# Splitting the last unit's final three weighted expert rows between TensorE and VectorE before the closing layer norm

A Trainium2 kernel in raw Bass, reviewed for correctness before it was run.

## The reference

~~~python
import math
import jax
import jax.numpy as jnp
from jax import lax
import numpy as np
D_MODEL = 1024
BATCH = 1
SEQ = 256
DEPTH = 1
ATTN_HEADS = 8
HEAD_DIM = 64
ATTN_WIDTH = ATTN_HEADS * HEAD_DIM
IDX_HEADS = 8
IDX_DIM = 32
MAX_TOPK_KEYS = 256
Q_BLOCK = 64
SSD_HEADS = 8
SSD_HEAD_DIM = 64
SSD_WIDTH = SSD_HEADS * SSD_HEAD_DIM
SSD_GROUPS = 2
D_STATE = 128
CONV_WIDTH = 4
CHUNK = 128
MIX_WIDTH = ATTN_WIDTH + SSD_WIDTH
PEER_HEADS = 8
N_KEYS = 128
N_EXPERTS = N_KEYS * N_KEYS
PEER_QUERY_DIM = 256
PEER_HALF = PEER_QUERY_DIM // 2
PEER_SUB_TOPK = 16
PEER_TOPK = 16
TOK_BLOCK = 128
ROPE_THETA = 10000.0
LN_EPS = 1e-5
DEEPNORM_ALPHA = (2 * DEPTH) ** 0.25
DEEPNORM_BETA = (8 * DEPTH) ** -0.25
IN_SIZES = (ATTN_WIDTH, ATTN_WIDTH, ATTN_WIDTH, IDX_HEADS * IDX_DIM, IDX_DIM, IDX_HEADS,
            SSD_WIDTH, SSD_WIDTH + 2 * SSD_GROUPS * D_STATE, SSD_HEADS)
IN_WIDTH = sum(IN_SIZES)
SPLIT_POINTS = tuple(sum(IN_SIZES[:i + 1]) for i in range(len(IN_SIZES) - 1))
XBC_WIDTH = SSD_WIDTH + 2 * SSD_GROUPS * D_STATE
kernel_name = "hymba_dsa_ssd_peer_deepnorm"
def layer_norm(x, g, b):
    xf = x.astype(jnp.float32)
    mu = jnp.mean(xf, -1, keepdims=True)
    var = jnp.mean(jnp.square(xf - mu), -1, keepdims=True)
    y = (xf - mu) * lax.rsqrt(var + LN_EPS)
    return (y * g.astype(jnp.float32) + b.astype(jnp.float32)).astype(x.dtype)
def rope(x, positions):
    d = x.shape[-1]
    inv = ROPE_THETA ** (-jnp.arange(0, d, 2, dtype=jnp.float32) / d)
    ang = positions.astype(jnp.float32)[..., None] * inv
    ang = ang.reshape(ang.shape[:2] + (1,) * (x.ndim - 3) + ang.shape[-1:])
    cos = jnp.cos(ang).astype(x.dtype)
    sin = jnp.sin(ang).astype(x.dtype)
    x1, x2 = x[..., : d // 2], x[..., d // 2:]
    return jnp.concatenate([x1 * cos - x2 * sin, x2 * cos + x1 * sin], axis=-1)
def dsa_attention(q, k, v, iq, ik, iw, positions):
    bsz, seq, _ = q.shape
    q = rope(q.reshape(bsz, seq, ATTN_HEADS, HEAD_DIM), positions)
    k = rope(k.reshape(bsz, seq, ATTN_HEADS, HEAD_DIM), positions)
    v = v.reshape(bsz, seq, ATTN_HEADS, HEAD_DIM)
    iq = rope(iq.reshape(bsz, seq, IDX_HEADS, IDX_DIM), positions)
    ik = rope(ik, positions)
    iw = iw * (IDX_HEADS ** -0.5)
    topk = min(MAX_TOPK_KEYS, seq // 4)
    nb = seq // Q_BLOCK
    key_pos = jnp.arange(seq)
    def blockify(a):
        return a.reshape((bsz, nb, Q_BLOCK) + a.shape[2:]).swapaxes(0, 1)
    def one_block(args):
        qb, iqb, iwb, start = args
        t = start + jnp.arange(Q_BLOCK)
        rel = jax.nn.relu(jnp.einsum('bqhd,bsd->bqhs', iqb, ik) * (IDX_DIM ** -0.5))
        score = jnp.einsum('bqh,bqhs->bqs', iwb, rel).astype(jnp.float32)
        causal = key_pos[None, :] <= t[:, None]
        score = jnp.where(causal[None], score, -jnp.inf)
        _, idx = lax.top_k(score, topk)
        kg = jax.vmap(lambda kb, ib: kb[ib])(k, idx)
        vg = jax.vmap(lambda vb, ib: vb[ib])(v, idx)
        logits = jnp.einsum('bqhd,bqkhd->bqhk', qb, kg).astype(jnp.float32) * (HEAD_DIM ** -0.5)
        valid = idx <= t[None, :, None]
        logits = jnp.where(valid[:, :, None, :], logits, -jnp.inf)
        p = jax.nn.softmax(logits, axis=-1).astype(vg.dtype)
        return jnp.einsum('bqhk,bqkhd->bqhd', p, vg)
    starts = jnp.arange(nb, dtype=jnp.int32) * Q_BLOCK
    out = lax.map(one_block, (blockify(q), blockify(iq), blockify(iw), starts))
    return out.swapaxes(0, 1).reshape(bsz, seq, ATTN_WIDTH)
def segsum(a):
    t = a.shape[-1]
    ac = jnp.cumsum(a, axis=-1)
    seg = ac[..., :, None] - ac[..., None, :]
    mask = jnp.tril(jnp.ones((t, t), dtype=bool))
    return jnp.where(mask, seg, -jnp.inf)
def ssd_scan(xs, dt, a, bm, cm):
    bsz, seq, nh, hp = xs.shape
    nc = seq // CHUNK
    rep = nh // bm.shape[2]
    bm = jnp.repeat(bm, rep, axis=2)
    cm = jnp.repeat(cm, rep, axis=2)
    n = bm.shape[-1]
    xc = (xs * dt[..., None]).reshape(bsz, nc, CHUNK, nh, hp)
    bc = bm.reshape(bsz, nc, CHUNK, nh, n)
    cc = cm.reshape(bsz, nc, CHUNK, nh, n)
    ac = (dt * a).reshape(bsz, nc, CHUNK, nh).transpose(0, 3, 1, 2)
    a_cum = jnp.cumsum(ac, axis=-1)
    decay_in = jnp.exp(segsum(ac))
    cb = jnp.einsum('bclhn,bcshn->bhcls', cc, bc)
    y_diag = jnp.einsum('bhcls,bcshp->bclhp', cb * decay_in, xc)
    decay_to_end = jnp.exp(a_cum[..., -1:] - a_cum).transpose(0, 2, 3, 1)
    states = jnp.einsum('bclhn,bclhp->bchpn', bc, xc * decay_to_end[..., None])
    states = jnp.concatenate([jnp.zeros_like(states[:, :1]), states], axis=1)
    chunk_decay = jnp.exp(segsum(jnp.pad(a_cum[..., -1], ((0, 0), (0, 0), (1, 0)))))
    carried = jnp.einsum('bhzc,bchpn->bzhpn', chunk_decay, states)[:, :-1]
    y_off = jnp.einsum('bclhn,bchpn->bclhp', cc, carried) * jnp.exp(a_cum).transpose(0, 2, 3, 1)[..., None]
    return (y_diag + y_off).reshape(bsz, seq, nh, hp)
def ssd_mixer(z, xbc, dt, conv_w, conv_b, dt_bias, a_log, d_skip, norm_w):
    bsz, seq, _ = z.shape
    xbc = lax.conv_general_dilated(
        xbc, conv_w[:, None, :].astype(xbc.dtype), window_strides=(1,),
        padding=[(CONV_WIDTH - 1, 0)], dimension_numbers=('NWC', 'WIO', 'NWC'),
        feature_group_count=XBC_WIDTH) + conv_b.astype(xbc.dtype)
    xbc = jax.nn.silu(xbc).astype(jnp.float32)
    xs = xbc[..., :SSD_WIDTH].reshape(bsz, seq, SSD_HEADS, SSD_HEAD_DIM)
    bm = xbc[..., SSD_WIDTH:SSD_WIDTH + SSD_GROUPS * D_STATE].reshape(bsz, seq, SSD_GROUPS, D_STATE)
    cm = xbc[..., SSD_WIDTH + SSD_GROUPS * D_STATE:].reshape(bsz, seq, SSD_GROUPS, D_STATE)
    dt = jax.nn.softplus(dt.astype(jnp.float32) + dt_bias.astype(jnp.float32))
    a = -jnp.exp(a_log.astype(jnp.float32))
    y = ssd_scan(xs, dt, a, bm, cm) + xs * d_skip.astype(jnp.float32)[:, None]
    y = y.reshape(bsz, seq, SSD_WIDTH) * jax.nn.silu(z.astype(jnp.float32))
    yg = y.reshape(bsz, seq, SSD_GROUPS, SSD_WIDTH // SSD_GROUPS)
    yg = yg * lax.rsqrt(jnp.mean(jnp.square(yg), -1, keepdims=True) + LN_EPS)
    y = yg.reshape(bsz, seq, SSD_WIDTH) * norm_w.astype(jnp.float32)
    return y.astype(z.dtype)
def token_mix(x, positions, w_in, conv_w, conv_b, dt_bias, a_log, d_skip, norm_w, w_out):
    proj = x @ w_in
    q, k, v, iq, ik, iw, z, xbc, dt = jnp.split(proj, SPLIT_POINTS, axis=-1)
    attn = dsa_attention(q, k, v, iq, ik, iw, positions)
    ssd = ssd_mixer(z, xbc, dt, conv_w, conv_b, dt_bias, a_log, d_skip, norm_w)
    return jnp.concatenate([attn, ssd], axis=-1) @ w_out
def peer(h, wq, k1, k2, u, v):
    bsz, seq, dm = h.shape
    xt = h.reshape(-1, dm)
    ntok = xt.shape[0]
    q = (xt @ wq).reshape(ntok, PEER_HEADS, 2, PEER_HALF)
    s1 = jnp.einsum('nhd,kd->nhk', q[:, :, 0], k1).astype(jnp.float32)
    s2 = jnp.einsum('nhd,kd->nhk', q[:, :, 1], k2).astype(jnp.float32)
    v1, i1 = lax.top_k(s1, PEER_SUB_TOPK)
    v2, i2 = lax.top_k(s2, PEER_SUB_TOPK)
    cand = (v1[..., :, None] + v2[..., None, :]).reshape(ntok, PEER_HEADS, -1)
    cidx = (i1[..., :, None] * N_KEYS + i2[..., None, :]).reshape(ntok, PEER_HEADS, -1)
    best, pos = lax.top_k(cand, PEER_TOPK)
    eidx = jnp.take_along_axis(cidx, pos, axis=-1).reshape(ntok, PEER_HEADS * PEER_TOPK)
    gate = jax.nn.softmax(best, axis=-1).reshape(ntok, PEER_HEADS * PEER_TOPK).astype(h.dtype)
    nb = ntok // TOK_BLOCK
    def one_block(args):
        xb, ib, gb = args
        act = jax.nn.gelu(jnp.einsum('td,tkd->tk', xb, u[ib]), approximate=False) * gb
        return jnp.einsum('tk,tkd->td', act, v[ib])
    out = lax.map(one_block, (xt.reshape(nb, TOK_BLOCK, dm),
                              eidx.reshape(nb, TOK_BLOCK, -1),
                              gate.reshape(nb, TOK_BLOCK, -1)))
    return out.reshape(bsz, seq, dm)
def setup_inputs(seed: int = 0) -> dict:
    key = jax.random.key(seed)
    ks = jax.random.split(key, 20)
    f32 = jnp.float32
    x = jax.random.normal(ks[0], (BATCH, SEQ, D_MODEL), f32)
    positions = jnp.broadcast_to(jnp.arange(SEQ, dtype=jnp.int32), (BATCH, SEQ))
    col_scale = jnp.ones((IN_WIDTH,), f32).at[2 * ATTN_WIDTH:3 * ATTN_WIDTH].set(DEEPNORM_BETA)
    w_in = jax.random.normal(ks[1], (DEPTH, D_MODEL, IN_WIDTH), f32) * (D_MODEL ** -0.5) * col_scale
    conv_w = jax.random.normal(ks[2], (DEPTH, CONV_WIDTH, XBC_WIDTH), f32) * (CONV_WIDTH ** -0.5)
    conv_b = 0.02 * jax.random.normal(ks[3], (DEPTH, XBC_WIDTH), f32)
    dt0 = jnp.exp(jax.random.uniform(ks[4], (DEPTH, SSD_HEADS), f32, math.log(1e-3), math.log(1e-1)))
    dt_bias = dt0 + jnp.log(-jnp.expm1(-dt0))
    a_log = jnp.log(jax.random.uniform(ks[5], (DEPTH, SSD_HEADS), f32, 1.0, 16.0))
    d_skip = 1.0 + 0.1 * jax.random.normal(ks[6], (DEPTH, SSD_HEADS), f32)
    ssm_norm_w = 1.0 + 0.02 * jax.random.normal(ks[7], (DEPTH, SSD_WIDTH), f32)
    w_out = jax.random.normal(ks[8], (DEPTH, MIX_WIDTH, D_MODEL), f32) * (MIX_WIDTH ** -0.5) * DEEPNORM_BETA
    ln1_g = 1.0 + 0.02 * jax.random.normal(ks[9], (DEPTH, D_MODEL), f32)
    ln1_b = 0.02 * jax.random.normal(ks[10], (DEPTH, D_MODEL), f32)
    peer_wq = jax.random.normal(ks[11], (DEPTH, D_MODEL, PEER_HEADS * PEER_QUERY_DIM), f32) * (D_MODEL ** -0.5)
    peer_k1 = jax.random.normal(ks[12], (DEPTH, N_KEYS, PEER_HALF), f32) * (PEER_HALF ** -0.5)
    peer_k2 = jax.random.normal(ks[13], (DEPTH, N_KEYS, PEER_HALF), f32) * (PEER_HALF ** -0.5)
    peer_u = jax.random.normal(ks[14], (DEPTH, N_EXPERTS, D_MODEL), f32) * (D_MODEL ** -0.5)
    peer_v = jax.random.normal(ks[15], (DEPTH, N_EXPERTS, D_MODEL), f32) * DEEPNORM_BETA
    ln2_g = 1.0 + 0.02 * jax.random.normal(ks[16], (DEPTH, D_MODEL), f32)
    ln2_b = 0.02 * jax.random.normal(ks[17], (DEPTH, D_MODEL), f32)
    return {"x": x, "positions": positions, "w_in": w_in, "conv_w": conv_w, "conv_b": conv_b,
            "dt_bias": dt_bias, "a_log": a_log, "d_skip": d_skip, "ssm_norm_w": ssm_norm_w,
            "w_out": w_out, "ln1_g": ln1_g, "ln1_b": ln1_b, "peer_wq": peer_wq,
            "peer_k1": peer_k1, "peer_k2": peer_k2, "peer_u": peer_u, "peer_v": peer_v,
            "ln2_g": ln2_g, "ln2_b": ln2_b}
def reference(x, positions, w_in, conv_w, conv_b, dt_bias, a_log, d_skip, ssm_norm_w,
              w_out, ln1_g, ln1_b, peer_wq, peer_k1, peer_k2, peer_u, peer_v, ln2_g, ln2_b):
    for i in range(DEPTH):
        mix = token_mix(x, positions, w_in[i], conv_w[i], conv_b[i], dt_bias[i], a_log[i],
                        d_skip[i], ssm_norm_w[i], w_out[i])
        x = layer_norm(DEEPNORM_ALPHA * x + mix, ln1_g[i], ln1_b[i])
        ffn = peer(x, peer_wq[i], peer_k1[i], peer_k2[i], peer_u[i], peer_v[i])
        x = layer_norm(DEEPNORM_ALPHA * x + ffn, ln2_g[i], ln2_b[i])
    return x
_drawn_inputs = setup_inputs
def setup_inputs(seed=0):
    import zlib
    import numpy as np
    out = dict(_drawn_inputs(seed))
    spreads = {}
    factors = {}
    for name, (base, spread) in spreads.items():
        noise = np.random.default_rng([zlib.crc32(name.encode()), seed]).standard_normal(out[name].shape)
        drawn = base * np.exp(spread * noise) if base else spread * noise
        out[name] = jnp.asarray(drawn.astype(out[name].dtype))
    for name, factor in factors.items():
        out[name] = (out[name] * factor).astype(out[name].dtype)
    return out
~~~

## The kernel before

This version passed the check below.

Parts that the change does not touch are left out, as marked.

~~~python
from contextlib import ExitStack
import concourse.bass as bass
import numpy as np
from concourse import mybir
P = 128
D_MODEL, SEQ = 1024, 256
TILES = SEQ // P
KT = D_MODEL // P
HEADS, HEAD_DIM = 8, 64
ATTN_WIDTH = HEADS * HEAD_DIM
IDX_HEADS, IDX_DIM = 8, 32
TOPK_KEYS = min(256, SEQ // 4)
SSD_HEADS, SSD_WIDTH, GROUPS, CONV_WIDTH = 8, 512, 2, 4
GROUP_HEADS = SSD_HEADS // GROUPS
IDX_COLS = IDX_HEADS * IDX_DIM + IDX_DIM + IDX_HEADS
XBC_WIDTH = SSD_WIDTH + 2 * GROUPS * P
CT = XBC_WIDTH // P
Q0, K0, V0, I0 = 0, ATTN_WIDTH, 2 * ATTN_WIDTH, 3 * ATTN_WIDTH
Z0 = I0 + IDX_COLS
X0 = Z0 + SSD_WIDTH
DT0 = X0 + XBC_WIDTH
PEER_HEADS, N_KEYS, PEER_TOPK = 8, 128, 16
SIDES = 2 * PEER_HEADS
UNITS = TILES * PEER_HEADS
SLOTS = PEER_TOPK
ROPE_THETA, LN_EPS = 10000.0, 1e-5
ALPHA = 2.0 ** 0.25
TWO_PI = 2.0 * np.pi
TWO_PI_HI = 6.28125
TWO_PI_MID = float(np.float32(np.round((TWO_PI - TWO_PI_HI) * 2.0 ** 20) / 2.0 ** 20))
TWO_PI_LO = float(np.float32(TWO_PI - TWO_PI_HI - TWO_PI_MID))
ROUND_MAGIC = 1.5 * 2.0 ** 23
SIN_LIMIT = 3.1415925
NON_CAUSAL, TAKEN, TAKEN_BELOW, NOT_SELECTED = -3.0e38, -3.4e38, -3.2e38, -1.0e30
HALF_FREQS = HEAD_DIM // 2 + IDX_DIM // 2
PSUM_BANKS = 8
IDX_PARTS = [range(0, 1), range(1, 2), range(2, 4), range(4, 6), range(6, 8)]
WARM_MATMULS = 5
LAST_APART = 3
# ... lines 40 to 76 left out
def build_layer(nc, x, x_columns, positions, row_vectors, w_idx, w_q, w_in, ssm_norm_w,
                w_out, ln1_g, ln1_b, peer_wq, keys_and_taps, expert_uv, ln2_g, ln2_b, out):
    f32, i32, u32 = mybir.dt.float32, mybir.dt.int32, mybir.dt.uint32
    ALU, ACT, AX = mybir.AluOpType, mybir.ActivationFunctionType, mybir.AxisListType
    job_bank, job_use, bank_uses = bank_plan()
    early = first_slots()
    EARLY_UNITS = len(early) // SLOTS
    LOOP_FIRST, LOOP_TURNS = PEER_HEADS + 1, 3
    assert LOOP_FIRST + 2 * LOOP_TURNS == UNITS - 1
    LN2_UNIT = 5
    LATE_QUERIES = {4 * 2 + 1 + n: (n % 2, 4 + n // 2) for n in range(2 * (PEER_HEADS - 4))}
# ... lines 88 to 90 left out
    with ctx:
        def sb(name, words, dtype=f32):
            return ctx.enter_context(nc.sbuf_tensor(name, [P, words], dtype))
        def sem(name):
            return ctx.enter_context(nc.semaphore(name))
        CHUNK, SLOT = KT * 512, 2 * D_MODEL
        arena = sb("arena", SLOTS * SLOT)
        SCRATCH = 0
        def view(tensor, at, *dims):
            size = int(np.prod(dims))
            flat = tensor[:, at:at + size]
# ... lines 102 to 109 left out
        RAW_LEN = SEQ + CONV_WIDTH - 1
# ... lines 111 to 127 left out
        x_t = ctx.enter_context(nc.sbuf_tensor("x_t", [P, KT, SEQ], f32))
        h_t = x_t
        HALF_CHUNK = KT * 256
        mix = sb("mix", 1024 + HALF_CHUNK)
        PEER_QS = 4
# ... lines 133 to 154 left out
        cb_masked = ctx.enter_context(nc.sbuf_tensor("cb_masked", [P, GROUPS, P], f32))
# ... lines 156 to 159 left out
        select_bias = ctx.enter_context(nc.sbuf_tensor("select_bias", [P, TILES, SEQ], f32))
# ... lines 161 to 175 left out
        top_v = ctx.enter_context(nc.sbuf_tensor("top_v", [P, 2, 16], f32))
        top_i = ctx.enter_context(nc.sbuf_tensor("top_i", [P, 2, 16], u32))
        top_if = ctx.enter_context(nc.sbuf_tensor("top_if", [P, 2, 16], f32))
        best, neg_best = sb("best", 16), sb("neg_best", 1)
        best_pos = sb("best_pos", 16, u32)
        pos_ij = ctx.enter_context(nc.sbuf_tensor("pos_ij", [P, 2, 16], u32))
        pos_ijf = ctx.enter_context(nc.sbuf_tensor("pos_ijf", [P, 2, 16], f32))
        picked = ctx.enter_context(nc.sbuf_tensor("picked", [P, 2, 16], f32))
        iota16 = sb("iota16", 16)
        expert = ctx.enter_context(nc.sbuf_tensor("expert", [P, 2, 16], i32))
        last_rows = ctx.enter_context(nc.sbuf_tensor("last_rows", [P, LAST_APART, 2], i32))
        alpha_ident = upper
        gate_e, gate_sum = sb("gate_e", 16), sb("gate_sum", 1)
        gate = ctx.enter_context(nc.sbuf_tensor("gate", [P, 2, 16], f32))
        dots = ctx.enter_context(nc.sbuf_tensor("dots", [P, 2, 16], f32))
        gelu = ctx.enter_context(nc.sbuf_tensor("gelu", [P, 2, 16], f32))
        weight = ctx.enter_context(nc.sbuf_tensor("weight", [P, 2, 16], f32))
        banks = [ctx.enter_context(nc.psum_tensor(f"bank{n}", [P, 512], f32)) for n in range(PSUM_BANKS)]
# ... lines 194 to 213 left out
        cum_store = nc.dram_tensor("cum_store", (TILES * SSD_HEADS, P), f32, kind="Internal").ap()
# ... lines 215 to 225 left out
        HALVES_READ = {10: 1, 12: 2, 14: 3, 4: 4}
# ... lines 227 to 229 left out
        SUM_BACK = 6
# ... lines 231 to 244 left out
        def wait_job(engine, job):
            engine.wait_ge(full(job), use(job))
        def step_rows(source, some, columns):
            rows = source[some[0] * P * columns:(some[-1] + 1) * P * columns]
            return rows.rearrange("(p k n) -> p k n", p=P, k=len(some))
# ... lines 250 to 282 left out
        def queries_of(t, h):
            return peer_q_t[:, query_order.index((t, h)) % PEER_QS, :, :]
        def slots_of(u):
            return early[u * SLOTS:(u + 1) * SLOTS] if isinstance(u, int) and u < EARLY_UNITS else turn
        def fills(u, j):
# ... lines 288 to 290 left out
            return u - EARLY_UNITS + 1 + early.count(slot)
        def slot_groups(u):
            sizes = (4, 4, 4, 4)
            if isinstance(u, int):
# ... lines 295 to 299 left out
            return [range(end - size, end) for size, end in zip(sizes, ends)]
        def groups_done(u, g):
            if isinstance(u, int) and u < 2:
                return 8 * u + g + 1
# ... lines 304 to 309 left out
        def _(sp):
            def load_chunk(name, source, first):
                sp.dma_start(chunk(places[name]), source[:, :, first:first + 512]).then_inc(w_in_sem[name], 16)
            def load_part(h, n):
                pieces = head_weights(h)
# ... lines 315 to 325 left out
            sp.dma_start(keys_taps[:, :], keys_and_taps).then_inc(keys_in, 16)
            sp.wait_ge(idx_in[len(IDX_PARTS) - 1], 32)
            for name in ("k", "xbc0", "xbc1", "v", "z"):
                load_chunk(name, w_rows, columns[name])
            wait_job(sp, ("proj_idx", 1))
            load_chunk("out1", w_out_rows, 512)
            wait_job(sp, ("proj_q", 1))
            sp.dma_start(x_sb, x.rearrange("(t p) n -> p t n", p=P)).then_inc(x_in, 16)
            for place, source in ((norm_w[:, :], ssm_norm_w), (ln_gb[:, 0, :], ln1_g), (ln_gb[:, 1, :], ln1_b)):
                sp.dma_start(place, cast_rows(source)).then_inc(ln1_in, 16)
            wait_job(sp, ("proj_k", 1))
            load_chunk("out0", w_out_rows, 0)
# ... lines 338 to 353 left out
            for n, source in enumerate((ln2_g, ln2_b)):
                sp.dma_start(ln2_rows[2 * n:2 * n + 2, :], source.rearrange("(a b) -> a b", a=2)).then_inc(ln2_in, 16)
            for t in range(TILES):
                for half in range(2):
                    part = slice(half * 512, (half + 1) * 512)
                    sp.wait_ge(result_ready, 2 * t + half + 1)
                    sp.dma_start(out[t * P:(t + 1) * P, part], x_sb[:, t, part]).then_inc(out_stored, 16)
            sp.wait_ge(out_stored, 2 * 16 * TILES)
        @block.gpsimd
        def _(pool):
# ... lines 364 to 374 left out
            pool.iota(iota16[:, :], pattern=[[1, 16]], base=0, channel_multiplier=0,
                      allow_small_or_imprecise_dtypes=True).then_inc(consts_ready, 1)
            last_readers = {0: ("pv", 1), 2: ("T_y", 1), 3: ("peer_q", 1, 7), 5: ("proj_v", 1),
                            6: ("out", 1, 1), 7: ("out", 1, 1), 8: ("out", 1, 0), 9: ("out", 1, 0),
                            11: ("proj_xbc", 1, 0), 13: ("proj_xbc", 1, 1), 15: ("proj_z", 1)}
            def gather_unit(u, parity, n=SLOTS):
                if isinstance(u, int) and u == 0:
                    pool.wait_ge(first_experts, 1)
                else:
                    pool.wait_ge(experts_ready, u + 1)
                for j, slot in enumerate(slots_of(u)[:n]):
                    if isinstance(u, int) and u == 0 and j == 8:
                        pool.wait_ge(experts_ready, 1)
                    if isinstance(u, int) and u < EARLY_UNITS:
# ... lines 389 to 391 left out
                        if slot in before:
                            pool.wait_ge(slot_used, len(before) - before[::-1].index(slot))
                        elif slot == 1:
                            pool.wait_ge(conv_ready, 2 * TILES)
# ... lines 396 to 399 left out
                    else:
                        pool.wait_ge(slot_used, (u - 1) * SLOTS + j + 1)
                        pool.sem_inc(rows_asked, 1)
                    pool.indirect_dma_start(
# ... lines 404 to 414 left out
            for part in range(2):
                for n in range(LAST_APART):
                    j = SLOTS - LAST_APART + n
                    at = slots_of(u)[j] * SLOT + part * D_MODEL
                    if part == 0:
                        pool.wait_ge(slot_used, (u - 1) * SLOTS + j + 1)
                        pool.sem_inc(rows_asked, 1)
                    pool.indirect_dma_start(
                        out=arena[:, at:at + D_MODEL], out_offset=None, in_=half_rows,
                        in_offset=bass.IndirectOffsetOnAxis(ap=last_rows[:, n, part:part + 1], axis=0),
                    ).then_inc(last_values_in[n] if part else rows_in[slots_of(u)[j]], 16)
        @block.tensor
        def _(pe):
# ... lines 428 to 477 left out
            def running_sums(t):
                job = ("cum_col", t)
                wait_bank(pe, job)
                mm(bank(job)[:, 0:SSD_HEADS], lhsT=upper[:, :], rhs=dta[:, t * SSD_HEADS:(t + 1) * SSD_HEADS],
                   start=True, stop=True).then_inc(full(job), 1)
                if t == 0:
                    job = ("cum_rows",)
                    wait_bank(pe, job)
                    mm(bank(job)[0:TILES * SSD_HEADS, 0:P], lhsT=dta[:, :], rhs=upper[:, :], start=True, stop=True).then_inc(full(job), 1)
            def logits_of(t, some=range(4)):
                pe.wait_ge(qk_t_ready, 2 * t + 2)
# ... lines 489 to 521 left out
            def y_diagonal(t):
# ... lines 523 to 526 left out
                for h in range(SSD_HEADS):
                    last = mm(bank(job)[:, h * 64:(h + 1) * 64], lhsT=decay[:, h, :], rhs=xdt[:, h, :],
                              start=True, stop=True)
                last.then_inc(full(job), 1)
            def transposed_attention(t):
# ... lines 532 to 536 left out
            def project_out(t, half, ks):
                job = ("out", t, half)
                if ks[0] == 0:
                    pe.wait_ge(w_in_sem[f"out{half}"], 16)
                    wait_bank(pe, job)
                    pe.wait_ge(attn_t_ready, t + 1)
                else:
                    pe.wait_ge(y_t_ready, t + 1)
                for k in ks:
# ... lines 546 to 549 left out
            def transposed_h(t, half):
                pe.wait_ge(h_ready, 2 * t + half + 1)
                transposes(("T_h", t, half), [x_sb[:, t, k * P:(k + 1) * P] for k in range(4 * half, 4 * half + 4)])
            def queries(t, h):
                job = ("peer_q", t, h)
                pe.wait_ge(w_in_sem[f"wq{h}"], 16 * len(head_weights(h)))
                for n in range(2):
                    job = ("first_q",) if (t, h, n) == (0, 0, 0) else ("peer_q", t, h)
                    if n == 0 or (t, h) == (0, 0):
                        wait_bank(pe, job)
                    for k in range(KT):
                        if n == 0 and k % 4 == 0:
                            pe.wait_ge(h_t_ready, 2 * t + k // 4 + 1)
                        last = mm(bank(job)[:, n * P:(n + 1) * P], lhsT=head_row(h, k)[:, n * P:(n + 1) * P],
# ... lines 564 to 566 left out
            def carry_state():
# ... lines 568 to 570 left out
                for g in range(GROUPS):
                    heads = slice(g * GROUP_HEADS, (g + 1) * GROUP_HEADS)
                    last = mm(bank(job)[:, g * 256:(g + 1) * 256], lhsT=b_nat[:, g, :],
                              rhs=xdt_end[:, heads, :].rearrange("p a b -> p (a b)"), start=True, stop=True)
                last.then_inc(full(job), 1)
            def scores_of_keys(t, h):
                job = ("key_scores", t, h)
                if (t, h) == (0, 0):
                    job = ("first_scores",)
                    pe.wait_ge(first_side_taken, 1)
                    wait_bank(pe, job)
                    mm(bank(job)[:, 0:P], lhsT=queries_of(0, 0)[:, 0, :], rhs=keys_t[:, 0, :], start=True, stop=True).then_inc(full(job), 1)
                    project_xbc_rows(1, 0, range(3, 4))
                job, sides = ("key_scores", t, h), range((t, h) == (0, 0), 2)
                pe.wait_ge(peer_q_ready, query_order.index((t, h)) + 1)
                wait_bank(pe, job)
                for n in sides:
                    last = mm(bank(job)[:, n * P:(n + 1) * P], lhsT=queries_of(t, h)[:, n, :],
                              rhs=keys_t[:, n, :], start=True, stop=True)
                last.then_inc(full(job), 1)
            def sum_slots(u, tile, some=range(SLOTS), first_unit=False, last_unit=False):
                for j in some:
                    pe.wait_ge(scaled_ready, u * SLOTS + j + 1)
                    at = slots_of(u)[j] * SLOT + D_MODEL
                    for k in range(KT):
                        last = mm(banks[2 * tile + k // 4][:, (k % 4) * P:(k % 4 + 1) * P], lhsT=arena[:, at + k * P:at + (k + 1) * P],
                                  rhs=ident[:, :], is_transpose=True, start=first_unit and j == 0 and k % 4 == 0,
                                  stop=last_unit and j == SLOTS - 1, skip_group_check=True)
                    last.then_inc(slot_used, 1)
            def sum_back(t):
                for half in range(2):
                    pe.wait_ge(sum_copied[half], t + 1)
                    for n in range(4):
                        last = mm(banks[SUM_BACK + half][:, n * P:(n + 1) * P], lhsT=sum_t[:, 4 * half + n, :], rhs=ident[:, :],
                                  is_transpose=True, start=False, stop=t == 0, skip_group_check=True)
                    last.then_inc(half_back[half], 1)
            def add_residual(t):
                pe.wait_ge(alpha_ready, 1)
                for half in range(2):
                    mm(banks[SUM_BACK + half][:, :], lhsT=alpha_ident[:, :], rhs=x_sb[:, t, half * 512:(half + 1) * 512],
                       start=True, stop=False, skip_group_check=True)
            def sum_last_slots(u, some):
                for j in some:
                    pe.wait_ge(diag_ready, j + 1)
                    if j >= SLOTS - LAST_APART:
                        pe.wait_ge(last_values_in[j - SLOTS + LAST_APART], 16)
                    for half in range(2):
                        at = slots_of(u)[j] * SLOT + D_MODEL + half * 512
                        last = mm(banks[SUM_BACK + half][:, :], lhsT=diag[:, j % 8, :], rhs=arena[:, at:at + 512],
                                  start=False, stop=j == SLOTS - 1, skip_group_check=True)
                        if j == SLOTS - 1:
                            last.then_inc(half_back[half], 1)
                    if j < SLOTS - 1:
                        last.then_inc(slot_used, 1)
            def spread_ln2(part):
                job = ("ln2", part)
                pe.wait_ge(ln2_in, 2 * 16)
                wait_bank(pe, job)
                mm(bank(job)[:, :], lhsT=ident[0:4, part:part + 1].broadcast_to([4, P]), rhs=ln2_rows[0:4, :],
                   start=True, stop=True).then_inc(full(job), 1)
            def sum_group(u, g):
                sum_slots(u, u // PEER_HEADS, slot_groups(u)[g], first_unit=u % PEER_HEADS == 0)
            ATTN, SSD = range(0, 4), range(4, 8)
            pe.wait_ge(warm_ready, 1)
            for n in range(WARM_MATMULS):
                mm(bank(("proj_idx", 0))[:, 0:P], lhsT=warm[:, 0:P], rhs=warm[:, P:2 * P], start=True, stop=True)
            pe.wait_ge(consts_ready, 4)
            for part, some in enumerate(IDX_PARTS):
                pe.wait_ge(idx_in[part], 32)
                for t in range(TILES):
                    project(("proj_idx", t), "idx", t, IDX_COLS + SSD_HEADS, ks=some)
            for half in range(2):
                pe.wait_ge(w_in_sem[f"q{half}"], 16)
                project(("proj_q", 0), "q", 0, ks=range(4 * half, 4 * half + 4))
            project(("proj_q", 1), "q", 1)
            for t in range(TILES):
                pe.wait_ge(idx_nat_ready, t + 1)
                transposes(("T_idx", t), [idx_nat[:, t, n * P:(n + 1) * P] for n in range(3)])
            pe.wait_ge(keys_in, 16)
            pe.wait_ge(w_in_sem["k"], 16)
            project(("proj_k", 0), "k", 0)
            index_dots(0)
            project(("proj_k", 1), "k", 1)
            transposed_qk(0, 0)
            transposed_qk(1, 0)
            index_dots(1)
            pe.wait_ge(dta_ready, 1)
            running_sums(0)
            logits_of(0)
            for n in range(2):
# ... lines 661 to 712 left out
            for g in range(GROUPS):
                last = mm(bank(job)[:, g * 256:(g + 1) * 256], lhsT=xbc[:, 6 + g, P:SEQ],
                          rhs=state_t[:, g * 256:(g + 1) * 256], start=True, stop=True)
            last.then_inc(full(job), 1)
            sum_group(0, 4)
# ... lines 718 to 776 left out
        def _(act):
# ... lines 778 to 919 left out
            def weigh_slots(u, parity, g):
                last, group = isinstance(u, int) and u == UNITS - 1, slot_groups(u)[g]
                part = slice(group[0], group[-1] + 1)
                act.wait_ge(dots_ready, groups_done(u, g))
                run(gelu[:, parity, part], dots[:, parity, part], ACT.Gelu).then_inc(gelu_ready, 1)
                if g == 0:
                    act.wait_ge(gate_ready, u + 1)
                act.wait_ge(gelu_ready, groups_done(u, g))
                for j in group:
                    done = run(weight[:, parity, j:j + 1], gelu[:, parity, j:j + 1], ACT.Copy, scale=gate[:, parity, j:j + 1])
                done.then_inc(weight_ready, 1)
                act.wait_ge(weight_ready, groups_done(u, g))
                for j in group:
                    if last:
                        if j >= 8:
                            act.wait_ge(slot_used, u * SLOTS + j - 7)
                        run(diag[:, j % 8, :], ident[:, :], ACT.Copy, scale=weight[:, parity, j:j + 1]).then_inc(diag_ready, 1)
                    else:
                        at = slots_of(u)[j] * SLOT + D_MODEL
                        run(arena[:, at:at + D_MODEL], arena[:, at:at + D_MODEL], ACT.Copy,
                            scale=weight[:, parity, j:j + 1]).then_inc(scaled_ready, 1)
            def copy_sum(t):
                act.wait_ge(slot_used, ((t + 1) * PEER_HEADS - t) * SLOTS)
                for half in range(2):
                    run(sum_t[:, 4 * half:4 * half + 4, :], banks[2 * t + half][:, :].rearrange("p (a b) -> p a b", a=4),
# ... lines 945 to 1069 left out
        def _(dve):
# ... lines 1071 to 1105 left out
            dve.wait_ge(rope_ready, 1)
            def rope(source, dest, heads, dim, t):
                first, n = (0, HEAD_DIM // 2) if dim == HEAD_DIM else (HEAD_DIM // 2, IDX_DIM // 2)
                sin, cos = (sin_cos4[:, s, t, first:first + n].unsqueeze(1).broadcast_to([P, 2 * heads, n]) for s in range(2))
# ... lines 1110 to 1117 left out
            IQ, IK = IDX_HEADS * IDX_DIM, IDX_DIM
# ... lines 1119 to 1168 left out
            def convolve(t, n):
                dve.wait_ge(raw_ready, 2 * t + n + 1)
                for k in range(CONV_WIDTH - 1):
                    for c in range(4 * n, 4 * n + 4):
                        mine = xbc[:, c, t * P:(t + 1) * P]
                        ins = stt(mine, xbc_raw[:, c, t * P + k:t * P + k + P], conv_t[:, k * CT + c:k * CT + c + 1], mine, ALU.mult, ALU.add)
                    if k < CONV_WIDTH - 2:
                        link(ins)
# ... lines 1177 to 1191 left out
            def take_logits(t):
# ... lines 1193 to 1195 left out
                for n in range(4):
                    job = ("logits", t, n)
                    wait_job(dve, job)
                    h = pairs_of(n)[0]
                    stt(logits[:, h:h + 3:2, 0:nk], bank_view(job, 2, nk), HEAD_DIM ** -0.5,
                        select_bias[:, t, 0:nk].unsqueeze(1).broadcast_to([P, 2, nk]), ALU.mult, ALU.add).then_inc(free(job), 1)
                    dve.wait_ge(free(job), use(job))
                if t == 0:
# ... lines 1204 to 1239 left out
                dve.wait_ge(free(job), use(job))
                dve.sem_inc(attn_ready, 1)
            def take_ssd(t):
                wide = lambda a: a.unsqueeze(2).broadcast_to([P, SSD_HEADS, 64])
                if t:
                    job = ("y_off",)
                    wait_job(dve, job)
                    link(tt(xdt_end, bank_view(job, SSD_HEADS, 64), wide(exp_cum[:, :]), ALU.mult))
                    dve.sem_inc(free(job), 1)
                    link(tt(y_ssd, y_ssd, xdt_end, ALU.add))
                job = ("y_diag", t)
                wait_job(dve, job)
                link(tt(y_ssd, bank_view(job, SSD_HEADS, 64), y_ssd, ALU.add))
                dve.sem_inc(free(job), 1)
                flat = y_ssd.rearrange("p a b -> p (a b)")
                dve.wait_ge(z_ready, t + 1)
                link(tt(flat, flat, z_silu[:, t, :], ALU.mult))
                for g in range(GROUPS):
                    part = flat[:, g * 256:(g + 1) * 256]
                    ins = stt(xdt.rearrange("p a b -> p (a b)")[:, g * 256:(g + 1) * 256], part, 1.0, part, ALU.mult, ALU.mult,
                              accum_out=squares[:, g:g + 1])
                link(ins)
                ts(rms[:, :], squares[:, :], 1.0 / 256, LN_EPS, ALU.mult, ALU.add).then_inc(rms_arg_ready, 1)
            def scale_ssd(t):
                flat = y_ssd.rearrange("p a b -> p (a b)")
                dve.wait_ge(rms_ready, t + 1)
                link(nc.vector.reciprocal(rms[:, :], rms[:, :]))
                for g in range(GROUPS):
                    part = slice(g * 256, (g + 1) * 256)
                    ins = stt(flat[:, part], flat[:, part], rms[:, g:g + 1], norm_w[:, part], ALU.mult, ALU.mult)
                ins.then_inc(y_ready, 1)
            halves = [slice(half * 512, (half + 1) * 512) for half in range(2)]
            def half_stats(t, half):
                add_mixed(t, half, halves[half])
                link(nc.vector.bn_stats(stats[:, 6 * half:6 * half + 6], x_sb[:, t, halves[half]]))
            def sum_stats(t, half):
                dve.wait_ge(half_back[half], 1 + 2 * t)
                link(nc.vector.bn_stats(stats[:, 6 * half:6 * half + 6], banks[SUM_BACK + half][:, :]))
            def centre(t, summed=False):
                link(nc.vector.bn_aggr(moments[:, :], stats[:, :]))
                ts(rstd[:, :], moments[:, 1:2], LN_EPS, None, ALU.add).then_inc(var_ready, 1)
                for half, part in enumerate(halves):
                    source = banks[SUM_BACK + half][:, :] if summed else x_sb[:, t, part]
                    ins = stt(x_sb[:, t, part], source, moments[:, 0:1], ln_gb[:, 0, part], ALU.subtract, ALU.mult)
                link(ins)
                if summed:
                    dve.sem_inc(sum_added, 2)
            def spread(t, n, done):
                dve.wait_ge(std_ready, n + 1)
                link(nc.vector.reciprocal(rstd[:, :], rstd[:, :]))
                for part in halves:
                    stt(x_sb[:, t, part], x_sb[:, t, part], rstd[:, :], ln_gb[:, 1, part], ALU.mult, ALU.add).then_inc(done, 1)
            def normalise(t, n, done, summed=False):
                centre(t, summed)
                spread(t, n, done)
            def add_mixed(t, half, part):
                job = ("out", t, half)
                wait_job(dve, job)
                stt(x_sb[:, t, part], x_sb[:, t, part], ALPHA, bank(job)[:, :], ALU.mult, ALU.add).then_inc(free(job), 1)
                dve.wait_ge(free(job), use(job))
            rope_qk(0, 0)
            rope_qk(0, 1)
            dve.wait_ge(keys_in, 16)
            rope_qk(1, 0)
            sum_scores(0)
            select_keys(0, range(0, 2))
            rope_qk(1, 1)
            select_keys(0, range(2, TOPK_KEYS // 8))
            dve.sem_inc(scratch_roped, 1)
            link(nc.vector.memset(xbc_raw[:, :, 0:CONV_WIDTH - 1], 0.0))
            take_cum(0)
            take_logits(0)
            sum_scores(1)
            convolve(0, 0)
            decay_argument(0)
            select_keys(1, range(0, 3))
            convolve(0, 1)
            select_keys(1, range(3, 5))
            source_side(0)
# ... lines 1319 to 1330 left out
            def route_sides(u):
                first = isinstance(u, int) and u == 0
                if first:
                    halves_of = [bank(("first_scores",))[:, 0:P], bank(("key_scores", 0, 0))[:, P:2 * P]]
                    wait_job(dve, ("first_scores",))
                elif isinstance(u, int):
                    sides = scores_at(u).rearrange("p (s k) -> p s k", s=2)
                    halves_of = [sides[:, s, :] for s in range(2)]
                else:
                    sides = side_scores
                    halves_of = [sides[:, s, :] for s in range(2)]
                    link(copy(sides.rearrange("p a b -> p (a b)"), scores_at(u)))
                dve.sem_inc(searches, 1)
                for s in range(2):
                    if first and s == 1:
                        wait_job(dve, ("key_scores", 0, 0))
                        dve.sem_inc(searches, 1)
# ... lines 1348 to 1365 left out
            def name_experts(parity, some, side=16):
                n, bits = len(some), side.bit_length() - 1
                part = slice(some[0], some[-1] + 1)
                nc.vector.tensor_single_scalar(pos_ij[:, 0, part], best_pos[:, part], bits, ALU.logical_shift_right)
# ... lines 1370 to 1376 left out
                link(tt(oh, oh, top_if[:, :, 0:side].unsqueeze(2).broadcast_to([P, 2, n, side]), ALU.mult))
                link(nc.vector.tensor_reduce(picked[:, :, part], oh, AX.X, ALU.add))
                return stt(expert[:, parity, part], picked[:, 0, part], float(N_KEYS), picked[:, 1, part], ALU.mult, ALU.add)
            def name_first_pairs():
                few = view(mid, 2048, 8, 8)
                link(tt(few, top_v[:, 0, 0:8].unsqueeze(2).broadcast_to([P, 8, 8]),
                        top_v[:, 1, 0:8].unsqueeze(1).broadcast_to([P, 8, 8]), ALU.add))
                flat = few.rearrange("p a b -> p (a b)")
                copy(top_if[:, :, 0:8], top_i[:, :, 0:8])
# ... lines 1386 to 1402 left out
            def route_pairs(parity):
                link(tt(cand, top_v[:, 0, :].unsqueeze(2).broadcast_to([P, 16, 16]),
                        top_v[:, 1, :].unsqueeze(1).broadcast_to([P, 16, 16]), ALU.add))
                flat = cand.rearrange("p a b -> p (a b)")
                copy(top_if[:, :, :], top_i[:, :, :])
# ... lines 1408 to 1419 left out
                link(tt(one_hot, one_hot, top_if[:, :, :].unsqueeze(2).broadcast_to([P, 2, 16, 16]), ALU.mult))
                link(nc.vector.tensor_reduce(picked[:, :, :].rearrange("p s k -> p (s k)"), oh, AX.X, ALU.add))
                stt(expert[:, parity, :], picked[:, 0, :], float(N_KEYS), picked[:, 1, :], ALU.mult, ALU.add).then_inc(experts_ready, 1)
            def finish_gate(u, parity):
                dve.wait_ge(gate_exp_ready, u + 1)
                link(nc.vector.reciprocal(gate_sum[:, :], gate_sum[:, :]))
                ts(gate[:, parity, :], gate_e[:, :], gate_sum[:, :], None, ALU.mult).then_inc(gate_ready, 1)
            def dot_slots(u, tile, parity, g):
                for j in slot_groups(u)[g]:
                    slot = slots_of(u)[j]
                    dve.wait_ge(rows_in[slot], 16 * fills(u, j))
                    rows = arena[:, slot * SLOT:slot * SLOT + D_MODEL]
                    ins = stt(rows, x_rows[:, bass.ds(tile * D_MODEL, D_MODEL)], 1.0, rows,
                              ALU.mult, ALU.mult, accum_out=dots[:, parity, j:j + 1])
                ins.then_inc(dots_ready, 1)
            def dot_unit(u, tile, parity):
                last = isinstance(u, int) and u == UNITS - 1
                if not last:
                    route_sides(u + 1)
                    route_pairs(1 - parity)
                crossing = isinstance(u, int) and u == PEER_HEADS
                for g in range(len(slot_groups(u))):
                    dot_slots(u, tile, parity, g)
                    if g == 0 and not last:
                        finish_gate(u + 1, 1 - parity)
                    if crossing and g == 1:
                        sum_stats(0, 0)
                    if crossing and g == 2:
                        sum_stats(0, 1)
                        dve.wait_ge(ln2_ready, 4)
                        centre(0, summed=True)
                if crossing:
                    spread(0, TILES, result_ready)
# ... lines 1453 to 1474 left out
            dot_slots(0, 0, 0, 7)
            scale_ssd(1)
            finish_gate(1, 1)
            scores_in(0, 2)
            route_sides(2)
            dot_slots(1, 0, 1, 0)
            dot_slots(1, 0, 1, 1)
            route_pairs(0)
            dot_slots(1, 0, 1, 2)
            for half in range(2):
                half_stats(1, half)
            centre(1)
            dot_slots(1, 0, 1, 3)
            spread(1, 1, h_ready)
            finish_gate(2, 0)
            for g in range(4, 8):
                dot_slots(1, 0, 1, g)
            dve.wait_ge(h_ready, 2 * TILES)
            dve.sem_inc(ln1_done, 1)
            for u in range(2, LOOP_FIRST):
                scores_in((u + 1) // PEER_HEADS, (u + 1) % PEER_HEADS)
                before = count[0]
                dot_unit(u, u // PEER_HEADS, u % 2)
                if u < PEER_HEADS:
                    per_unit = count[0] - before + 1
            dve.wait_ge(scores_ready, len(score_order))
            base = count[1]
            with dve.Fori(0, LOOP_TURNS) as i:
                for n in range(2):
                    count[1] = base + i * 2 * per_unit
                    dot_unit(2 * i + LOOP_FIRST + n, 1, (LOOP_FIRST + n) % 2)
            count[1] = base + (LOOP_TURNS - 1) * 2 * per_unit
            for part in range(2):
                ins = ts(last_rows[:, :, part], expert[:, 1, SLOTS - LAST_APART:], 2.0, float(part), ALU.mult, ALU.add)
            ins.then_inc(last_rows_ready, 1)
            dot_unit(UNITS - 1, TILES - 1, 1)
            for half in range(2):
                sum_stats(TILES - 1, half)
            normalise(TILES - 1, 2 * TILES - 1, result_ready, summed=True)
def kernel(**inputs):
    import concourse.bacc as bacc
    from concourse.bass_utils import run_bass_kernel_spmd
    row = lambda name: np.ascontiguousarray(np.asarray(inputs[name])[0])
    freqs = lambda d: (np.float32(ROPE_THETA) ** (-np.arange(0, d, 2, dtype=np.float32) / np.float32(d))).astype(np.float32)
    x, w_in = row("x"), row("w_in")
    by_step = lambda a: np.concatenate([a.reshape(KT, P, -1)[part[0]:part[-1] + 1].transpose(1, 0, 2).reshape(-1)
                                        for part in IDX_PARTS])
    arrays = {"x": x, "x_columns": by_step(x.T), "positions": np.ascontiguousarray(row("positions").reshape(TILES, P).T)}
    arrays["row_vectors"] = np.concatenate([freqs(HEAD_DIM), freqs(IDX_DIM), row("dt_bias"), row("a_log"), row("d_skip")])
    arrays["w_idx"] = by_step(np.concatenate([w_in[:, I0:Z0], w_in[:, DT0:]], axis=1))
    q_columns = w_in[:, Q0:Q0 + 512].reshape(2, KT // 2, P, 512).transpose(0, 2, 1, 3)
    arrays["w_q"] = np.ascontiguousarray(q_columns).reshape(2, P, KT // 2 * 512)
    taps = np.concatenate([row("conv_w"), row("conv_b")[None]]).reshape((CONV_WIDTH + 1) * CT, P)
    for name in ("w_in", "ssm_norm_w", "w_out", "ln1_g", "ln1_b", "peer_wq"):
        arrays[name] = row(name)
    by_head = arrays["peer_wq"].reshape(KT, P, PEER_HEADS, 2 * P).transpose(2, 1, 0, 3)
    arrays["peer_wq"] = np.ascontiguousarray(by_head).reshape(PEER_HEADS, P, KT * 2 * P)
    arrays["keys_and_taps"] = np.ascontiguousarray(np.concatenate([row("peer_k1").T, row("peer_k2").T, taps.T], axis=1))
    arrays["expert_uv"] = np.concatenate([row("peer_u"), row("peer_v")], axis=1)
    arrays["ln2_g"], arrays["ln2_b"] = row("ln2_g"), row("ln2_b")
    nc = bacc.Bacc("TRN2", target_bir_lowering=False, num_devices=1, dynamic_dma_scratch_size=4096)
    args = [nc.dram_tensor(f"in_{n}", a.shape, mybir.dt.from_np(a.dtype), kind="ExternalInput").ap() for n, a in arrays.items()]
    out = nc.dram_tensor("out", (SEQ, D_MODEL), mybir.dt.float32, kind="ExternalOutput").ap()
    build_layer(nc, *args, out)
    got = run_bass_kernel_spmd(nc, [{f"in_{n}": a for n, a in arrays.items()}], core_ids=[0])
    return got.results[0]["out"].reshape(1, SEQ, D_MODEL)
~~~

## The change

The kernel ends on a serial tail: the last three expert value rows arrive, are weighted and summed, and only then can the second layer norm of tile 1 start. The change keeps TensorE on the first 512 columns for all sixteen slots, but stops its work on the second 512 columns after slot 12. VectorE then adds the last three rows of those columns itself, with one multiply-add per slot from the arena and the `weight` column. The first multiply-add also moves the partial sum from PSUM into `x_sb`, and the statistics and centring of that half then read `x_sb`.

~~~diff
--- before.py
+++ after.py
@@ -613,16 +613,14 @@
                 for j in some:
                     pe.wait_ge(diag_ready, j + 1)
                     if j >= SLOTS - LAST_APART:
                         pe.wait_ge(last_values_in[j - SLOTS + LAST_APART], 16)
-                    for half in range(2):
+                    for half in range(1 if j >= SLOTS - LAST_APART else 2):
                         at = slots_of(u)[j] * SLOT + D_MODEL + half * 512
+                        done = j == SLOTS - 1 if half == 0 else j == SLOTS - LAST_APART - 1
                         last = mm(banks[SUM_BACK + half][:, :], lhsT=diag[:, j % 8, :], rhs=arena[:, at:at + 512],
-                                  start=False, stop=j == SLOTS - 1, skip_group_check=True)
-                        if j == SLOTS - 1:
-                            last.then_inc(half_back[half], 1)
-                    if j < SLOTS - 1:
-                        last.then_inc(slot_used, 1)
+                                  start=False, stop=done, skip_group_check=True)
+                    last.then_inc(half_back[0] if j == SLOTS - 1 else slot_used, 1)
             def spread_ln2(part):
                 job = ("ln2", part)
                 pe.wait_ge(ln2_in, 2 * 16)
                 wait_bank(pe, job)
@@ -1272,15 +1270,29 @@
             def half_stats(t, half):
                 add_mixed(t, half, halves[half])
                 link(nc.vector.bn_stats(stats[:, 6 * half:6 * half + 6], x_sb[:, t, halves[half]]))
             def sum_stats(t, half):
-                dve.wait_ge(half_back[half], 1 + 2 * t)
-                link(nc.vector.bn_stats(stats[:, 6 * half:6 * half + 6], banks[SUM_BACK + half][:, :]))
+                if (t, half) == (TILES - 1, 1):
+                    link(nc.vector.bn_stats(stats[:, 6:12], x_sb[:, t, halves[1]]))
+                else:
+                    dve.wait_ge(half_back[half], 1 + 2 * t)
+                    link(nc.vector.bn_stats(stats[:, 6 * half:6 * half + 6], banks[SUM_BACK + half][:, :]))
+            def add_last_values():
+                u = UNITS - 1
+                for n in range(LAST_APART):
+                    j = SLOTS - LAST_APART + n
+                    dve.wait_ge(weight_ready, groups_done(u, len(slot_groups(u)) - LAST_APART + n))
+                    dve.wait_ge(last_values_in[n], 16)
+                    if n == 0:
+                        dve.wait_ge(slot_used, u * SLOTS + j)
+                    at = slots_of(u)[j] * SLOT + D_MODEL + 512
+                    before = banks[SUM_BACK + 1][:, :] if n == 0 else x_sb[:, TILES - 1, halves[1]]
+                    link(stt(x_sb[:, TILES - 1, halves[1]], arena[:, at:at + 512], weight[:, 1, j:j + 1], before, ALU.mult, ALU.add))
             def centre(t, summed=False):
                 link(nc.vector.bn_aggr(moments[:, :], stats[:, :]))
                 ts(rstd[:, :], moments[:, 1:2], LN_EPS, None, ALU.add).then_inc(var_ready, 1)
                 for half, part in enumerate(halves):
-                    source = banks[SUM_BACK + half][:, :] if summed else x_sb[:, t, part]
+                    source = banks[SUM_BACK + half][:, :] if summed and t + half < TILES else x_sb[:, t, part]
                     ins = stt(x_sb[:, t, part], source, moments[:, 0:1], ln_gb[:, 0, part], ALU.subtract, ALU.mult)
                 link(ins)
                 if summed:
                     dve.sem_inc(sum_added, 2)
@@ -1507,9 +1519,10 @@
             for part in range(2):
                 ins = ts(last_rows[:, :, part], expert[:, 1, SLOTS - LAST_APART:], 2.0, float(part), ALU.mult, ALU.add)
             ins.then_inc(last_rows_ready, 1)
             dot_unit(UNITS - 1, TILES - 1, 1)
-            for half in range(2):
+            add_last_values()
+            for half in (1, 0):
                 sum_stats(TILES - 1, half)
             normalise(TILES - 1, 2 * TILES - 1, result_ready, summed=True)
 def kernel(**inputs):
     import concourse.bacc as bacc
~~~

## The check

The check is the build for the chip, then a run in the instruction-level simulator with its race detector on. The run must end, and the outputs must be finite and agree with the reference within bounds. The ways it can end:

A. it passes
B. a data race: two accesses to the same memory (SBUF, PSUM or DRAM) that nothing orders, a PSUM bank conflict among them
C. a semaphore race: a wait that different increments can meet, or an increment or clear that is not ordered with a wait and can change what the wait sees
D. deadlock or hang: instructions wait on each other for ever, whether the build finds the cycle, the simulator stops, or the run times out
E. NaN or inf turns up in an output or on the way
F. wrong values: finite, but they differ from the reference by more than the check allows
G. a read of memory that was never written or still holds another tile's data, or an access out of bounds
H. the build refuses the kernel: no space, an operand or instruction that the hardware rules do not allow, or a check of the builder such as low-precision accumulation
I. the chip stops the program with an error

## The review, before the run

**Bank 7 (`banks[SUM_BACK + 1]`).** TensorE writes it in `add_residual(1)`, `sum_back(1)` and `sum_last_slots` for j = 0..12. VectorE reads it once, for n = 0, after `dve.wait_ge(slot_used, u * SLOTS + j)`, which is 15·16 + 13 = 253. `slot_used` stands at 240 after unit 14, and each j ≤ 14 adds one, so 253 means slot 12 is done. For j = 12 the increment sits on the half-1 matmul, and `stop` is set there. For j = 13..15, `range(1 if j >= SLOTS - LAST_APART else 2)` touches only bank 6, so the read shares no bank with a TensorE write. The argument needs `sum_back(1)` to be issued before slot 12. That call is in left-out lines. If it sat between slot 12 and slot 13, bank 7 would be written during the read.

**Bank 6.** The increments of `half_back[0]` are `sum_back(0)`, `sum_back(1)` and slot 15, three in all. `sum_stats(1, 0)` waits for 1 + 2·1 = 3. `half_back[1]` now ends at 2. The only visible wait on it is `sum_stats(0, 1)`, which needs 1.

**Diagonal reuse.** ScalarE waits for `u * SLOTS + j - 7` before rewriting `diag[:, j % 8, :]`. The highest need is 248, from slot 7, which still increments after both halves. `slot_used` ends at 255 as before.

**`x_sb[:, 1, 512:]`.** VectorE now overwrites it earlier.
- TensorE's read in `add_residual(1)` opens the accumulation with `start=True`. It therefore precedes slot 12 in the same in-order stream, and 253 covers it.
- The dots of slots 14 and 15 appear to read the same bytes through `x_rows`. They are earlier VectorE instructions, ordered with the write by queue order alone, because the waits for n = 0 do not cover them. This is write-after-read on one in-order engine; the `link` calls in view guard reads after writes.
- The output store waits for `result_ready` 3 and 4, raised only in the final `spread`.

**`weight[:, 1, j]`.** Unit 15 has parity 1. The wait is `groups_done(u, len(slot_groups(u)) - LAST_APART + n)`. It is right if the last three groups of unit 15 end at slots 13, 14 and 15. The sizes are in left-out lines, but `LAST_APART` and the per-slot gathers fit singleton groups. ScalarE raises the same counts and waits on them itself.

**Arena values.** Offset `slot * SLOT + D_MODEL + 512` is the second half of the value row. `last_values_in[n]` reaches 16 from one DMA only. ScalarE does not scale the arena in the last unit (it takes the `diag` branch), so the weight is applied once. The dot's in-place product goes to the first `D_MODEL` words, which are disjoint from this read.

**Operands.** `stt` takes at most one PSUM input, in n = 0; later steps are SBUF only, all from partition 0 in fp32. Every step is linked, so n = 1, n = 2 and `bn_stats` read finished data.

**Statistics and centring.** `t + half < TILES` selects `x_sb` only for t = 1, half 1; tile 0 still reads both banks. Both six-word parts of `stats` are written before `bn_aggr`, so taking half 1 first is harmless.

**Deadlock.** VectorE enters `add_last_values` after its last `dots_ready`, so ScalarE can finish every weight and TensorE every slot without VectorE. No cycle appears.

**Links in the loop.** `per_unit` is measured in units 2 to 7, which the change leaves alone; the new links come after the loop.

**Numerics.** The three products are added in fp32, in slot order as before. The difference is rounding.

Least trusted place: the bank 7 read, which depends on where `sum_back(1)` stands. Next is the same-engine overwrite of `x_sb` behind the last two dots.

A 83%, B 8%, C 1%, D 2%, E 0.5%, F 3%, G 1%, H 1%, I 0.5%

Forecast: A.

## The result

The version failed with a data race.

~~~text
RaceCondition: Single-core race (core 0)
WRITE(x_sb) without proper synchronization with prior op READ(x_sb) which is DVE instruction #965, but this WRITE is only synchronized with DVE instructions through #963.
Prior Instruction I-6538 : DVE TensorScalarPtr wait:S[rows_in3]>=192 out=[dt.float32@arena_set+6144:[[32768, 128], [1, 1024]], dt.float32@dots_set+31:[[32, 128], [1, 1]]] in=[dt.float32@x_sb_set+1024:[[2048, 128], [1, 1024]], 1, dt.float32@arena_set+6144:[[32768, 128], [1, 1024]]] op0=AluOpType.mult reverse0=False op1=AluOpType.mult reverse1=False apply_transpose=False is_tensor_scalar_addr=False is_scalar_tensor_tensor=True is_tensor_tensor_scan=False negate_second_output=False  update:S[dots_ready]++1
Current Instruction I-6542 : DVE TensorScalarPtr wait:S[slot_used]>=253 out=[dt.float32@x_sb_set+1536:[[2048, 128], [1, 512]]] in=[dt.float32@arena_set+19968:[[32768, 128], [1, 512]], dt.float32@weight_set+29:[[32, 128], [1, 1]], dt.float32@bank7_set:[[512, 128], [1, 512]]] op0=AluOpType.mult reverse0=False op1=AluOpType.add reverse1=False apply_transpose=False is_tensor_scalar_addr=False is_scalar_tensor_tensor=True is_tensor_tensor_scan=False negate_second_output=False  update:S[vec_step]++1
~~~

## The repair

A later version passed the same check. Against the failing version:

~~~diff
--- before.py
+++ after.py
@@ -1272,18 +1272,19 @@
                 link(nc.vector.bn_stats(stats[:, 6 * half:6 * half + 6], x_sb[:, t, halves[half]]))
             def sum_stats(t, half):
                 if (t, half) == (TILES - 1, 1):
                     link(nc.vector.bn_stats(stats[:, 6:12], x_sb[:, t, halves[1]]))
                 else:
                     dve.wait_ge(half_back[half], 1 + 2 * t)
                     link(nc.vector.bn_stats(stats[:, 6 * half:6 * half + 6], banks[SUM_BACK + half][:, :]))
             def add_last_values():
                 u = UNITS - 1
+                dve.wait_ge(dots_ready, groups_done(u, len(slot_groups(u)) - 1))
                 for n in range(LAST_APART):
                     j = SLOTS - LAST_APART + n
                     dve.wait_ge(weight_ready, groups_done(u, len(slot_groups(u)) - LAST_APART + n))
                     dve.wait_ge(last_values_in[n], 16)
                     if n == 0:
                         dve.wait_ge(slot_used, u * SLOTS + j)
                     at = slots_of(u)[j] * SLOT + D_MODEL + 512
                     before = banks[SUM_BACK + 1][:, :] if n == 0 else x_sb[:, TILES - 1, halves[1]]
                     link(stt(x_sb[:, TILES - 1, halves[1]], arena[:, at:at + 512], weight[:, 1, j:j + 1], before, ALU.mult, ALU.add))
~~~

## Why

The fault lies between the last dots of unit 15 and the first multiply-add of `add_last_values`.

The prior access in the message is the dot of slot 15. Its accumulator goes to `dots_set+31`, which is 16 · 1 + 15, so parity 1 and j = 15. It reads `x_sb_set+1024` for 1024 words, the whole of tile 1, through `x_rows[:, bass.ds(tile * D_MODEL, D_MODEL)]`.

The current instruction is the trip n = 0. It takes `weight_set+29`, which is 16 + 13, so j = 13. It waits for `slot_used` ≥ 253 = 15 · 16 + 13 and reads `bank7`. It writes `x_sb_set+1536` for 512 words, the second half of what the dot reads.

Both run on VectorE, and no semaphore wait orders the write after the dot. The waits before n = 0 reach back as follows.

- `weight_ready` for slot 13's group comes from ScalarE, which first waited on `dots_ready` for that group.
- `slot_used` 253 comes from TensorE's slot 12. That needed `diag_ready` 13, and so the dot of slot 12.
- `last_values_in[0]` is a DMA and says nothing about the last dots.

The newest dot proved finished is therefore that of slot 13's group. The message says the write is synchronised "through #963" while the reader is #965. This fits one dot per group, with slots 13, 14 and 15 as #963, #964 and #965. The message itself ties only #965 to an instruction, so the slots given to the other two numbers are inferred. Slot 14's dot reads the same bytes and is just as uncovered.

The waits that would cover slots 14 and 15 belong to the trips n = 1 and n = 2, after the first write.

The version before the change had the order by a longer route. `centre` was then the first to write tile 1 of `x_sb` after the dots, behind `sum_stats`, which waited for `half_back[1]` ≥ 3. TensorE raised that third count only on slot 15, after `diag_ready` 16, which needed slot 15's weight and hence its dot. The change lets VectorE write the second half without that wait and puts nothing in its place for the reads by the dots of slots 14 and 15. The first half keeps the route, because `half_back[0]` still gets its third count from slot 15.

The repair is one line: `dve.wait_ge(dots_ready, groups_done(u, len(slot_groups(u)) - 1))`. It stands before the loop and asks for the count of unit 15's last group. The counter gets there only when the dots of slots 14 and 15 have both completed, so the write is ordered after both reads. It adds no deadlock, because those dots stand earlier in VectorE's own stream. It adds a real order rather than merely hiding the report.

Everything else in the change stays in the version that passed: the narrowed `range` in `sum_last_slots`, the `done` expression, the single `then_inc`, the branch in `sum_stats`, the `source` choice in `centre` and the order `(1, 0)`. None of these caused this failure.

The evidence does not show wrong values in the failing version. It also does not show what the extra wait costs.

## On a chip

Harm on a chip is not shown. The Trainium skill's VectorE page ("VectorE: DVE Perf Modes") reports stale data for a same-engine read after a write with no semaphore, but gives no measurement for a write after a read, which is the case here. The message proves only that no semaphore orders the two accesses.

## The review in hindsight

The review reached the exact pair and then let it go. It wrote that the dots of slots 14 and 15 are "ordered with the write by queue order alone, because the waits for n = 0 do not cover them." The tool reported this for the dot of slot 15.

The step that went wrong is the comfort taken from the next sentence: "This is write-after-read on one in-order engine; the `link` calls in view guard reads after writes." It assumed, without support, that the race detector takes the order of one engine's queue as synchronisation for a write after a read. That the visible `link` calls serve another hazard does not show that this one is exempt.

A comparison with the previous version would have told more. There the same bytes were first overwritten behind `half_back[half]` ≥ 3, which runs back through `diag_ready` and `weight_ready` to the last `dots_ready`. The change dropped the wait on `half_back[1]` and put the write ahead of the wait on `half_back[0]`, so neither path orders those reads before it, and the earlier pass said nothing in its favour.

The cause was thus named and ranked second among the doubtful places, with B at 8%, but the letter chosen was A. The bank 7 read, ranked first, was not what the tool objected to.

## What to carry to other kernels

When a change moves an engine's overwrite earlier, list every earlier read of those bytes, including reads on the same engine, and find the wait or explicit drain that orders each one before the write. A wait removed for one purpose may have carried that order through other engines. In the run above the race detector did not accept the order of one engine's queue for a write after a read. Here a wait on a counter that the last reader already increments passed the check; for such a wait, check that its count cannot be reached before every reader has finished.
